# A change to a kernel

A Trainium2 kernel in raw Bass. Each change is traced through the code before it is run; then its result is given, and at the end why.

## The inputs

From the reference program:

~~~python
D_MODEL = 1024
BATCH = 1
SEQ = 512
DEPTH = 1
D_MIX = D_MODEL
D_REC = D_MIX // 2
D_ATT = D_MIX - D_REC
N_LRU_BLOCKS = 8
LRU_BLOCK = D_REC // N_LRU_BLOCKS
LRU_C = 8.0
CONV_WIDTH = 4
HEAD_DIM = 64
N_HEADS = D_ATT // HEAD_DIM
DILATED_PATTERNS = ((128, 1), (512, 4), (2048, 16))
ROPE_THETA = 10000.0
NORM_EPS = 1e-6
NEG_INF = -1e30
D_IN_PROJ = 2 * D_REC + 4 * D_ATT
SPLIT_IDX = (D_REC, 2 * D_REC, 2 * D_REC + D_ATT, 2 * D_REC + 2 * D_ATT, 2 * D_REC + 3 * D_ATT)
GRID_W = 64
CTX_LEN = 256
N_BRANCH = 3
BRANCH_WIDTH = D_MODEL // 2
POOL_WINDOWS = (2, 4, 8, 16)
POOL_GROUPS = len(POOL_WINDOWS)
POOL_GROUP_DIM = BRANCH_WIDTH // POOL_GROUPS
DIFF_HEAD_DIM = 64
DIFF_HEADS = BRANCH_WIDTH // (2 * DIFF_HEAD_DIM)
DIFF_V_DIM = 2 * DIFF_HEAD_DIM
DIFF_QK_WIDTH = DIFF_HEADS * 2 * DIFF_HEAD_DIM
DIFF_V_WIDTH = DIFF_HEADS * DIFF_V_DIM
ROPE_AXIS_FREQS = DIFF_HEAD_DIM // 4
Q_BLOCK = 128
RWKV_HEAD = 64
RWKV_HEADS = BRANCH_WIDTH // RWKV_HEAD
DECAY_LORA = 64
def setup_inputs(seed=0):
    out = dict(first_inputs(seed))
    for name, value in second_inputs(seed + 1).items():
        if name != "x":
            out[name + "_2"] = value
    return out
def setup_inputs(seed=0):
    import zlib
    import numpy as np
    out = dict(_drawn_inputs(seed))
    spreads = {}
    factors = {'conv_b': 3.531,
     'b_rg_a': 8.0,
     'b_rg_x': 8.0,
     'norm1_g_2': 4.24,
     'norm2_g_2': 3.234,
     'pool_scale_2': 3.405,
     'q_norm_g_2': 8.0,
     'k_norm_g_2': 8.0,
     'lambda_qk_2': 4.548,
     'subln_g_2': 27.596,
     'decay_w2_2': 6.55,
     'aaa_a0_2': 2.711,
     'aaa_a2_2': 3.628,
     'k_k_2': 22.417,
     'k_a_2': 3.399,
     'gn_w_2': 43.028,
     'gn_b_2': 64.0}
    for name, (base, spread) in spreads.items():
        noise = np.random.default_rng([zlib.crc32(name.encode()), seed]).standard_normal(out[name].shape)
        drawn = base * np.exp(spread * noise) if base else spread * noise
        out[name] = jnp.asarray(drawn.astype(out[name].dtype))
    for name, factor in factors.items():
        out[name] = (out[name] * factor).astype(out[name].dtype)
    return out
~~~

## The kernel

This version passes the check below. Parts that the changes do not touch are left out, as marked.

~~~python
import math
from contextlib import ExitStack
import numpy as np
import concourse.bass as bass
from concourse import mybir
F = mybir.dt.float32
I32 = mybir.dt.int32
U32 = mybir.dt.uint32
ALU = mybir.AluOpType
ACT = mybir.ActivationFunctionType
AX = mybir.AxisListType.X
D = 1024
S = 512
# ... lines 14 to 19 left out
EPS = 1e-6
# ... lines 21 to 35 left out
CONST_SPEC = [
    ("ident", 128), ("ones", 128), ("blk64", 128), ("perm1", 128), ("perm2", 128), ("tri", 128),
# ... lines 38 to 58 left out
class Count:
    def __init__(self, sem):
        self.sem, self.n, self.at = sem, 0, {}
    def up(self, *name):
        self.n += 16
        self.at[name] = self.n
        return self.sem, 16
    def __getitem__(self, name):
        return self.sem, self.at.get(name if isinstance(name, tuple) else (name,), 0)
class Line:
    def __init__(self, sem, chain):
        self.sem, self.chain, self.at = sem, chain, {}
# ... lines 71 to 73 left out
    def wait_ge(self, *tokens):
        for sem, value in tokens:
            if value > self.seen.get(id(sem), 0):
                self.seen[id(sem)] = value
                self.e.wait_ge(sem, value)
    def then_inc(self, *name):
        if not self.chain:
            self.ins.then_inc(self.sem, 1)
            self.n += 1
        assert self.dry or self.at[name] == self.n, name
        assert not self.dry or name not in self.at, name
        self.at[name] = self.n
        return self
    def mark(self, *name):
        self.at[name] = self.n
    def last(self):
        return self.sem, self.n
    def __getitem__(self, name):
        name = name if isinstance(name, tuple) else (name,)
        return self.sem, self.at.get(name, 0) if self.dry else self.at[name]
# ... lines 94 to 112 left out
    def tt(self, out, a, b, op):
        self.begins()
        return self.ends(self.e.tensor_tensor(out, a, b, op))
    def ts(self, out, a, s1, s2, op0, op1=None):
        self.begins()
        if s2 is None:
            return self.ends(self.e.tensor_scalar(out, a, s1, None, op0))
        return self.ends(self.e.tensor_scalar(out, a, s1, s2, op0, op1))
    def stt(self, out, a, s, b, op0, op1):
        self.begins()
        return self.ends(self.e.scalar_tensor_tensor(out=out, in0=a, scalar=s, in1=b, op0=op0, op1=op1))
# ... lines 124 to 126 left out
    def rec(self, out, a):
        self.begins()
        return self.ends(self.e.reciprocal(out, a))
# ... lines 130 to 132 left out
    def red(self, out, a, op, negate=None):
        self.begins()
        return self.ends(self.e.tensor_reduce(out, a, AX, op, negate=negate))
# ... lines 136 to 150 left out
    def act(self, out, a, func, **kw):
        self.begins()
        return self.ends(self.e.activation(out, a, func, **kw))
    def mm(self, out, lhs, rhs, start, stop):
        return self.ends(self.e.matmul(out, lhs, rhs, start=start, stop=stop))
    def tr(self, out, a, ident):
        return self.ends(self.e.transpose(out, a, ident))
# ... lines 158 to 163 left out
    def take(self, ring, *name):
        i = self.turn.get(ring, 0)
        self.turn[ring] = i + 1
        banks = ring[i % len(ring)]
        banks = banks if isinstance(banks, tuple) else (banks,)
        tokens = [t for b in banks if self.who[b] is not None for t in self.freed.get(self.who[b], ())]
        for b in banks:
            self.who[b] = name
        if len(banks) == 1:
            self.place[name] = self.tile[:, banks[0], :]
        else:
            self.place[name] = self.tile[:, banks[0]:banks[-1] + 1, :].rearrange("p a b -> p (a b)")
        return tokens
    def __getitem__(self, name):
        return self.place[name if isinstance(name, tuple) else (name,)]
    def free(self, token, *name):
        self.freed[name] = (token,)
# ... lines 181 to 195 left out
    def get(self, w, dt=None, **dims):
        a = self.t[:, self.top:self.top + w]
        self.top += w
        assert self.top <= self.n, (self.top, self.n)
        if dt is not None:
            a = a.bitcast(dt)
        if dims:
            names = " ".join(dims)
            a = a.rearrange(f"p ({names}) -> p {names}", **dims)
        return a
def bc(ap, n):
    return ap.unsqueeze(2).broadcast_to([128, ap.shape[1], n])
def bm(ap, n):
    return ap.unsqueeze(1).broadcast_to([128, n, ap.shape[1]])
ALL8 = (0, 1, 2, 3, 4, 5, 6, 7)
MBANK = (7,)
GBANK = (5,)
BRBANK = (0, 1, 3, 4, 5, 7)
LBANK = (0, 1, 2, 3, 4, 5, 6)
# ... lines 215 to 224 stand in the diff
        self.bufs, self.counts = bufs, counts
        self.slot = {c: n % len(bufs) for n, c in enumerate(order)}
        self.before = {c: order[n - len(bufs)] for n, c in enumerate(order) if n >= len(bufs)}
    def buf(self, c):
        return self.bufs[self.slot[c]]
    def count(self, c):
        return self.counts[self.slot[c]]
    def landed(self, c):
        return self.count(c)["w", c]
MAIN_CHUNKS = [0, 1, 2, 3, 6, 7, 8, 9, 10, 11, 4, 5, *range(14, 24), 12, 13, 24, 25, *range(26, 34), *range(40, 45)]
# ... lines 235 to 272 left out
def steps(text):
    for s in text.split():
        name, at = (s.split(".") + [""])[:2]
        yield (name, *map(int, at), *[0] * (3 - len(at)))
def build(nc, T_):
# ... lines 278 to 292 left out
    with ctx:
        A_ = ctx.enter_context(nc.sbuf_tensor("arena", [128, NCOL], F))
        PSUM = ctx.enter_context(nc.psum_tensor("psum", [128, 8, 512], F))
        def sem(n):
            return ctx.enter_context(nc.semaphore(n))
        T, V, A, G, Y = Line(sem("s_pe"), False), Line(sem("s_dve"), True), Line(sem("s_act"), True), \
            Line(sem("s_pool"), True), Line(sem("s_sp"), False)
        ps = Psum(PSUM)
# ... lines 301 to 304 left out
        d_par, d_cst, d_x, d_bias, d_lnc, d_pos, d_wbd, d_na = [
            dma(n) for n in ("par", "cst", "x", "bias", "lnc", "pos", "wbd", "na")]
        d_mod = [dma(f"mod{i}") for i in range(3)]
        d_g1, d_n1, d_n3, d_tb, d_xd, d_br, d_rw, d_gn = [
            dma(n) for n in ("g1", "n1", "n3", "tb", "xd", "br", "rw", "gn")]
# ... lines 310 to 319 left out
        ar = Arena(A_, NCOL - 4096)
# ... lines 321 to 324 left out
        C = {n: cst[:, a:b] for n, (a, b) in CONSTS.items()}
        P = {n: par[:, a:b] for n, (a, b) in COLS.items()}
        ident, ones = C["ident"], C["ones"]
# ... lines 328 to 332 left out
        bias = ar.get(14 * 128)
# ... lines 334 to 356 left out
        ar.top = base + 2048
# ... lines 358 to 361 left out
        PW, lqb, SUB = ar.get(512, g=4, d=128), ar.get(256), ar.get(512)
        mark3 = ar.top
        PP = ar.get(4 * 528, m=4, s=528)
        pt = [ar.get(528) for _ in range(2)]
        B0 = ar.get(2048, m=4, s=512)
        QD, KD, VD = ar.get(2048, m=4, s=512), ar.get(3072, m=4, s=768), ar.get(3072, t=6, s=512)
        tmd = [ar.get(512) for _ in range(4)]
        B1, st2 = ar.get(2048, m=4, s=512), ar.get(64)
        Pm2 = [ar.get(768) for _ in range(2)]
# ... lines 371 to 377 stand in the diff
        YS = ar.get(2048, t=4, s=512)
        W2, A2, G2 = ar.get(512), ar.get(512), ar.get(512)
        mk_top = ar.top
        MK = ar.get(NMASK)
        IRK, COEF, STG, ka1 = ar.get(32, m=4, h=8), ar.get(32, t=4, h=8), ar.get(64), ar.get(4)
        MM = {n: MK[:, a:b] for n, (a, b) in MASKS.items()}
        mark4 = ar.top
        PR, vt, kt = [ar.get(772) for _ in range(2)], [ar.get(768) for _ in range(2)], [ar.get(768) for _ in range(2)]
        m01 = ar.get(16)
        ar.top = mark4
# ... lines 388 to 426 left out
        c4 = lambda n: slice(128 * n, 128 * n + 128)
# ... lines 428 to 431 left out
        ar.top = b01_top
# ... lines 433 to 436 left out
        ar.top = mark2 + 10240
# ... lines 438 to 460 left out
        ar.top = mark2 + 4096
        ht3 = [ar.get(1024) for _ in range(2)]
        tt_ = [ar.get(512) for _ in range(2)]
        ar.top = mark2 + 8192
# ... lines 465 to 467 left out
        ar.top = keep
# ... lines 469 to 478 left out
        ar.top = mark2 + 7168
# ... lines 480 to 505 left out
        def modulation_columns(j):
            T.wait_ge(A["mr", j], d_cst["cst"], *ps.take(ALL8, "mc", j))
            T.tr(ps["mc", j][:, 0:128], mrow[j % 3], ident)
            T.then_inc("mc", j)
        def turn8(name, n, h, ring):
            for half in range(2):
                T.wait_ge(*ps.take(ring, name, n, half))
                b = ps[name, n, half]
                for q in range(4):
                    T.tr(b[:, c4(q)], h[:, c4(4 * half + q)], ident)
                T.then_inc(name, n, half)
        def turn8_act(name, n, dst, i):
            A.wait_ge(T[name, n, 0])
            A.act(dst[:, 0:4, c4(i)], q4(ps[name, n, 0]), ACT.Copy).then_inc(name, n, 0)
# ... lines 520 to 542 left out
        def pre_scalar():
            def row(j):
# ... lines 545 to 547 left out
                A.act(mrow[j % 3], ps["mr", j][:, 0:128], ACT.Copy).then_inc("mr", j)
# ... lines 549 to 552 left out
            for i in range(4):
                A.act(sq1, X[:, i, :], ACT.Square, accum_out=small1[:, i:i + 1])
            A.wait_ge(V["eps"])
            A.act(small1[:, 12:16], small1[:, 0:4], ACT.Sqrt, bias=eps[:, 0:1], scale=1.0 / D).then_inc("sq1")
# ... lines 557 to 562 left out
            for j in (2, 3):
# ... lines 564 to 566 left out
                for k in (4 * j - 7, 4 * j - 5):
                    A.act(HT[:, k, :], HT[:, k, :], ACT.Identity, scale=mods[:, 8 + k:9 + k], bias=mods[:, k:k + 1])
                A.then_inc("ht", j)
        def pre_vector():
# ... lines 571 to 575 left out
            V.zero(eps[:, 0:1], value=EPS)
# ... lines 577 to 583 left out
            V.rec(small1[:, 24:28], small1[:, 12:16])
# ... lines 585 to 591 left out
            for j in (2, 3):
                columns(j)
                o = mods[:, 4 * j:4 * j + 4]
                V.stt(o, o, 1.0, P["npre"][:, 4 * j - 8:4 * j - 4], ALU.add, ALU.mult).then_inc("gmod", j)
# ... lines 596 to 630 left out
        def proj1_scalar():
            for t, (c, m) in enumerate(PROJ1):
                if t == 1:
# ... lines 634 to 637 left out
                    A.act(lw[2], lw[1], ACT.Exp).then_inc("lw2")
# ... lines 639 to 641 left out
                if c == 6:
                    A.act(XA[:, m, 4:516], b, ACT.Copy).then_inc("xa", m)
# ... lines 644 to 646 left out
                elif c == 10:
                    A.wait_ge(V["yan"])
                    A.act(VN[:, m, :], b, ACT.Copy).then_inc("v1", m)
# ... lines 650 to 653 left out
        def proj1_vector():
# ... lines 655 to 677 left out
            for c in (c1, c2, c3):
                V.stt(ang, rk, -c, ang, ALU.mult, ALU.add)
# ... lines 680 to 710 left out
        def ada_vector(j):
            V.wait_ge(T["w", ada_chunk(j)], d_bias["bias"])
# ... lines 713 to 716 left out
            V.tt(mrow[j % 3], ps["ada", j][:, 0:128], bias[:, c4(j - 4)], ALU.add).then_inc("ada", j)
# ... lines 718 to 728 left out
        def lru_gpsimd():
            G.dma(nbb, T_["norm_att"].partition_broadcast(128), d_na.up("na"))
            G.dma(bias, T_["bias"], d_bias.up("bias"))
# ... lines 732 to 751 left out
        def lru_scalar(t):
            m = t - 1
            if 0 <= m < 4:
                r_, i_, a_, s_ = lru_sets[m]
                for j, (bn, dst) in enumerate((("b_a", r_), ("b_x", i_))):
                    A.wait_ge(T["gate", m, j])
                    A.act(dst, ps["gate", m, j], ACT.Sigmoid, bias=P[bn][:, m:m + 1])
                    ps.free(A.last(), "gate", m, j)
                A.wait_ge(V["lw"])
                A.act(a_, r_, ACT.Exp, scale=lw[7][:, m:m + 1])
                A.act(s_, r_, ACT.Tanh, scale=lw[6][:, m:m + 1]).then_inc("th", m)
            m = t - 2
            if 0 <= m < 4:
                s_ = lru_sets[m][3]
                A.wait_ge(V["ms", m])
                A.act(s_, s_, ACT.Sqrt).then_inc("ms", m)
            if t == 8:
                A.wait_ge(V["ya", 3])
                for m in range(4):
                    A.act(squares[m], XC[:, m, :], ACT.Square).then_inc("rsq", m)
            if t == 10:
                A.wait_ge(T["rs"])
                A.act(norm, ps["rs"], ACT.Sqrt, bias=eps[:, 0:1], scale=1.0 / 512).then_inc("rsr")
                ps.free(A.last(), "rs")
        def lru_start_vector():
            V.wait_ge(A["lw2"])
            V.ts(lw[3], lw[2], 2.0, None, ALU.add)
            V.rec(lw[3], lw[3])
# ... lines 780 to 785 left out
            V.stt(lw[5], lw[5], 2.0, lw[2], ALU.mult, ALU.mult)
            V.stt(lw[5], lw[0], 0.0, lw[5], ALU.max, ALU.add)
            V.ts(lw[6], lw[5], 8.0, None, ALU.mult)
            V.ts(lw[7], lw[5], -8.0, None, ALU.mult).then_inc("lw")
        def lru_vector(t):
            cw = P["conv_w"]
            if t < 4:
# ... lines 793 to 795 left out
                for k in (1, 2, 3):
                    V.stt(xc, XA[:, t, 1 + k:513 + k], cw[:, 4 * k + t:4 * k + t + 1], xc, ALU.mult, ALU.add)
                V.then_inc("xc", t)
            m = t - 2
            if 0 <= m < 4:
# ... lines 801 to 803 left out
                V.rec(r_, r_)
                V.stt(s_, s_, 2.0, r_, ALU.mult, ALU.mult).then_inc("ms", m)
# ... lines 806 to 813 left out
            if t == 11:
                V.wait_ge(A["rsr"])
                V.rec(norm, norm)
                for m in range(4):
                    V.stt(XC[:, m, :], XC[:, m, :], P["norm_rec"][:, m:m + 1], norm, ALU.mult, ALU.mult)
                V.then_inc("yan")
        IT1 = [(i, h) for i in range(4) for h in range(8)]
        def att_tensor():
# ... lines 822 to 829 left out
            for x in range(len(IT1) + 3):
                if x + 1 < len(IT1):
                    scores(x + 1)
                if 0 <= x - 2 < len(IT1):
                    i, h = IT1[x - 2]
                    T.wait_ge(A["p1", x - 2], *ps.take(ABANK, "pt1", x - 2))
                    for j in range(i + 1):
                        T.tr(ps["pt1", x - 2][:, c4(j)], Pb[(x - 2) % 3][:, c4(j)], ident)
# ... lines 838 to 852 left out
        def att_gated_tensor(i):
            T.wait_ge(V["yb", i], *ps.take(ABANK if i < 3 else YTBANK, "yt", i))
            for q in range(4):
                T.tr(ps["yt", i][:, c4(q)], YB[i % 2][:, c4(q)], ident)
            T.then_inc("yt", i)
        def att_scalar():
            for x in range(len(IT1) + 3):
                if x < len(IT1):
# ... lines 861 to 866 left out
                    A.act(Pb[x % 3][:, 0:n], Sb[x % 3][:, 0:n], ACT.Exp, bias=st1[:, 56 + x % 3:57 + x % 3],
                          accum_out=st1[:, a:a + 1]).then_inc("p1", x)
                if 0 <= x - 2 < len(IT1):
# ... lines 870 to 873 left out
                    A.act(PTb[(x - 2) % 2][:, 0:n], ps["pt1", x - 2][:, 0:n], ACT.Copy).then_inc("pt1", x - 2)
                    ps.free(A.last(), "pt1", x - 2)
                if x in (11, 19, 27, 34):
                    i = (x - 11) // 8 if x < 34 else 3
                    A.wait_ge(V["yg", i])
                    A.act(sqj, YB[i % 2], ACT.Square, accum_out=st1[:, 40 + i:41 + i])
                if x in (12, 20, 28, 34):
                    i = (x - 12) // 8 if x < 34 else 3
                    A.act(st1[:, 44 + i:45 + i], st1[:, 40 + i:41 + i], ACT.Sqrt, bias=eps[:, 0:1],
                          scale=1.0 / 512).then_inc("yr", i)
# ... lines 884 to 887 left out
        def att_vector():
            V.wait_ge(d_lnc["lnc"], d_na["na"])
            for x in range(len(IT1) + 3):
                if x % 3 == 0 and x:
                    ada_vector(x // 3 + 3)
                if x < len(IT1):
# ... lines 894 to 898 left out
                    V.stt(s[:, 0:n], ps["s1", x][:, 0:n], 0.125, LNC[:, o:o + n], ALU.mult, ALU.add)
                    ps.free(V.last(), "s1", x)
                    V.red(st1[:, 56 + x % 3:57 + x % 3], s[:, 0:n], ALU.max, negate=True).then_inc("m1", x)
                if x % 8 == 0 and x > 15:
                    att_gated_vector((x - 16) // 8)
                if 0 <= x - 3 < len(IT1) and IT1[x - 3][1] == 7:
# ... lines 905 to 907 left out
                    V.rec(ri, st1[:, 8 + 8 * (i % 2):16 + 8 * (i % 2)])
# ... lines 909 to 911 left out
                    V.tt(y.rearrange("p (h d) -> p h d", h=8), b.rearrange("p (h d) -> p h d", h=8), bc(ri, 64), ALU.mult)
# ... lines 913 to 915 left out
                if x in (14, 22, 30, 34):
# ... lines 917 to 919 left out
                    V.rec(st1[:, 48 + i:49 + i], st1[:, 44 + i:45 + i])
                    V.stt(y, y, st1[:, 48 + i:49 + i], nbb, ALU.mult, ALU.mult).then_inc("yb", i)
# ... lines 922 to 969 left out
        def out1_scalar():
            def rms(x, n):
                A.act(sq2, x, ACT.Square, accum_out=nst[:, n:n + 1])
                A.act(nst[:, 16 + n:17 + n], nst[:, n:n + 1], ACT.Sqrt, bias=eps[:, 0:1], scale=1.0 / D).then_inc("nst", n)
            A.wait_ge(T["pv1", 31], V["yb", 3])
            for i in range(4):
# ... lines 976 to 980 left out
                A.act(msb[i % 2][:, 0:512], ps["mix", i, 0], ACT.Copy).then_inc("mix", i)
# ... lines 982 to 991 left out
        def out1_vector():
            def normed(x, n, g, b):
                h, k = ht2[NORMS.index(n) % 2], NORMS.index(n)
                V.wait_ge(A["nst", n])
                V.rec(nst[:, 32 + n:33 + n], nst[:, 16 + n:17 + n])
                if k > 1:
                    V.wait_ge(T["f2", NORMS[k - 2], 1])
                V.stt(h, x, nst[:, 32 + n:33 + n], g, ALU.mult, ALU.mult)
# ... lines 1000 to 1002 left out
            for i in range(4):
# ... lines 1004 to 1012 left out
                V.rec(nst[:, 40 + i:41 + i], nst[:, 24 + i:25 + i])
                V.stt(mx, mx, nst[:, 40 + i:41 + i], G1, ALU.mult, ALU.mult)
                V.tt(X[:, i, :], X[:, i, :], mx, ALU.add).then_inc("x1", i)
                if i == 0:
                    V.wait_ge(d_n1["n1"], d_n3["gs1"])
                    V.stt(gs1, gs1, 1.0, n1, ALU.add, ALU.mult)
                    V.stt(gsc, gsc, 1.0, n1, ALU.add, ALU.mult)
# ... lines 1020 to 1031 left out
        raw_of = {"q": lambda m: tmd[2 * (m % 2)], "k": lambda m: tmd[2 * (m % 2)], "kc": lambda m: KD[:, m, 0:256]}
        sq_of = {"q": lambda m: tmd[2 * (m % 2) + 1], "k": lambda m: tmd[2 * (m % 2) + 1],
                 "kc": lambda m: tmd[2 * (m % 2)][:, 0:256]}
# ... lines 1035 to 1038 left out
        def proj2_gpsimd():
# ... lines 1040 to 1042 left out
            G.dma(SUB, T_["subln"].partition_broadcast(128), d_tb.up("sub"))
# ... lines 1044 to 1046 left out
        def proj2_tensor():
# ... lines 1048 to 1051 left out
            def normed(n, m):
                yield
                w = wide(n)
                T.wait_ge(A["sq", n, m], *ps.take(ALL8, "bs", n, m))
# ... lines 1056 to 1080 left out
        def proj2_scalar():
            def normed(n, m):
# ... lines 1083 to 1088 left out
                A.act(sq_of[n](m), ps["p2", n, m][:, 0:w], ACT.Square).then_inc("sq", n, m)
                yield
                A.wait_ge(T["bs", n, m])
                A.act(sq_of[n](m), ps["bs", n, m][:, 0:w], ACT.Sqrt, bias=eps[:, 0:1], scale=1.0 / 64).then_inc("rt", n, m)
# ... lines 1093 to 1095 left out
            for n, m in TILES2:
                if n == "pool":
                    A.wait_ge(T["p2", n, m], V["pz"])
                    A.act(PP[:, m, 8:520], ps["p2", n, m], ACT.Copy).then_inc("pool", m)
                    ps.free(A.last(), "p2", n, m)
                    late.step()
                    if m == 3:
                        A.wait_ge(V["lq"])
                        A.act(small[:, 42:44], small[:, 40:42], ACT.Exp).then_inc("lq")
                elif n == "v":
                    A.wait_ge(T["p2", n, m])
                    A.act(VD[:, m, :], ps["p2", n, m], ACT.Copy).then_inc("v2", m)
# ... lines 1108 to 1113 left out
        def proj2_vector():
# ... lines 1115 to 1133 left out
            def normed(n, m):
                w, raw, sq = wide(n), raw_of[n](m), sq_of[n](m)
                yield
                V.wait_ge(A["rt", n, m])
                V.rec(sq, sq)
                V.stt(raw, ps["p2", n, m][:, 0:w], P["qn" if n == "q" else "kn"], sq, ALU.mult, ALU.mult).then_inc("nrm", n, m)
# ... lines 1140 to 1143 left out
                o = QD[:, m, :] if n == "q" else KD[:, m, 256:768]
                V.tt(o, raw, RP["cos2"], ALU.mult)
                V.wait_ge(T["rot2", n, m])
                V.tt(sq, ps["rot2", n, m], RP["sin2"], ALU.mult)
                ps.free(V.last(), "rot2", n, m)
                V.tt(o, o, sq, ALU.add).then_inc("qk", n, m)
# ... lines 1150 to 1152 left out
            for n, m in TILES2:
# ... lines 1154 to 1157 left out
                if (n, m) == ("pool", 3):
# ... lines 1159 to 1162 left out
                    V.red(small[:, 40:41], lqb[:, 0:64], ALU.add)
                    V.red(small[:, 41:42], lqb[:, 128:192], ALU.add).then_inc("lq")
                    V.wait_ge(A["lq"])
                    V.tt(lamc, small[:, 42:43], small[:, 43:44], ALU.subtract)
                    V.ts(lamc, lamc, 0.8 - 0.6 * math.exp(0.0), None, ALU.add)
            late.drain()
            V.mark("end2")
        IT2 = [(i, h) for i in range(4) for h in range(4)]
        NX = len(IT2)
        LAM1 = 1.0 - (0.8 - 0.6 * math.exp(0.0))
# ... lines 1173 to 1184 stand in the diff
                    T.wait_ge(W.landed(30), *ps.take(FBANK, "p3", fi))
                for k in ks:
                    T.mm(ps["p3", fi], wk(30)[:, k, c4(fi)], hl(k), k == 0, k == 7)
                if ks[-1] == 7:
                    T.then_inc("p3", fi)
            T.wait_ge(V["end2"], A["end2"])
# ... lines 1191 to 1216 stand in the diff
            out(3)
            T.mark("end3")
# ... lines 1219 to 1261 stand in the diff
                V.wait_ge(T["tb", i])
                V.cp(B1[:, :, c4(i)], q4(ps["tb", i])).then_inc("b1", i)
                ps.free(V.last(), "tb", i)
            for x in range(NX + 5):
                if x < NX:
                    o = 4 * (x % 2)
                    for mp in range(2):
# ... lines 1269 to 1275 stand in the diff
                    V.wait_ge(A["e2", x - 1, 1])
                    V.rec(rc, st2[:, 8 + o:9 + o])
                    V.stt(rc, sum0(*IT2[x - 1]), lamc, rc, ALU.mult, ALU.mult)
# ... lines 1279 to 1298 stand in the diff
        has_c = lambda fi: fi not in (0, 1, 2, 3, 14)
        end3 = lambda: (T["end3"], V["end3"], A["end3"], d_br["b1"], d_xd["x"])
        GJ = [(n, m) for n in range(3) for m in range(8)]
        def gate_load(i):
            n, m, h_ = i // 16, i // 2 % 8, i % 2
            if i > 2:
                Y.wait_ge(T["gw", i - 3])
            src = T_["w"][34 + 2 * n + m // 4, :, 1024 * (m % 4) + 512 * h_:1024 * (m % 4) + 512 * h_ + 512]
            Y.dma(GP3[i % 3].rearrange("p k n -> p (k n)"), src, d_gw[i % 3].up(i))
# ... lines 1308 to 1318 left out
        def proj3_tensor():
            def values(fi):
                for hf in range(2):
                    T.wait_ge(V["sh", fi], *ps.take(ALL8, "vt", fi, hf))
                    for q in range(4 - 2 * hf):
                        T.tr(ps["vt", fi, hf][:, c4(q)], vt[fi % 2][:, c4(4 * hf + q)], ident)
# ... lines 1325 to 1327 left out
            def keys(m):
# ... lines 1329 to 1334 left out
            for c, m, fi in TILES3:
# ... lines 1336 to 1350 left out
                if 4 <= fi < 8:
                    late.pend.append(keys(fi - 4))
# ... lines 1353 to 1356 left out
        def proj3_scalar():
            def values(fi):
                for hf in range(2):
                    n = 4 - 2 * hf
                    A.wait_ge(T["vt", fi, hf])
                    A.act(VR[:, 4 * hf:4 * hf + n, c4(fi - 8)], ps["vt", fi, hf][:, 0:n * 128].rearrange("p (q s) -> p q s", q=n),
                          ACT.Copy)
# ... lines 1364 to 1366 left out
            def keys(m):
                A.wait_ge(V["kk0", m])
                A.act(kt[m % 2], KK[:, m, :], ACT.Square).then_inc("kq", m)
                yield
                for hf, (o, n) in enumerate(((0, 512), (512, 256))):
                    A.wait_ge(T["kb", m, hf])
                    A.act(kt[m % 2][:, o:o + n], ps["kb", m, hf][:, 0:n], ACT.Sqrt, bias=eps[:, 2:3])
# ... lines 1374 to 1377 left out
            for c, m, fi in TILES3:
                if fi > 1:
                    A.wait_ge(V["sh", fi - 2])
                if has_c(fi):
                    A.wait_ge(T["p3c", fi])
                    A.act(PR[fi % 2][:, 1:257], ps["p3c", fi][:, 0:256], ACT.Copy)
# ... lines 1384 to 1386 left out
                A.act(PR[fi % 2][:, 258:770], ps["p3", fi], ACT.Copy).then_inc("p3", fi)
                ps.free(A.last(), "p3", fi)
                if 4 <= fi < 8:
                    g = keys(fi - 4)
# ... lines 1391 to 1399 left out
        def proj3_vector():
            def keys(m):
# ... lines 1402 to 1406 left out
                V.rec(q_, q_)
                V.tt(kc, kc, q_, ALU.mult)
            V.wait_ge(*end3())
            V.tt(IRK, C["ind"].rearrange("p (m h) -> p m h", m=4), bc(P["r_k"], 8), ALU.mult)
# ... lines 1411 to 1417 left out
            for c, m, fi in TILES3:
# ... lines 1419 to 1433 left out
                for dst, o, n in ((dl, 258, 512), (dc, 1, 256)):
                    if dst is not None:
                        V.ts(dst, pr[:, o:o + n], m01[:, fi:fi + 1], None, ALU.mult)
                        V.stt(dst, pr[:, o - 1:o - 1 + n], P["mu0"][:, fi:fi + 1], dst, ALU.mult, ALU.add)
                        V.stt(dst, pr[:, o + 1:o + 1 + n], P["mu1"][:, fi:fi + 1], dst, ALU.mult, ALU.add)
                V.then_inc("sh", fi)
                g = keys(fi - 4)
# ... lines 1441 to 1460 left out
        def gate_scalar(j):
# ... lines 1462 to 1465 left out
            A.act(GO, ps["gt", n, m], ACT.Copy).then_inc("gt", n, m)
# ... lines 1467 to 1469 left out
        rows = lambda i: slice(64 * i, 64 * i + 64)
        h8 = lambda a: a.rearrange("p (h n) -> p h n", h=8)
        cut = lambda i: slice(32 * i, 32 * i + 32)
# ... lines 1473 to 1486 left out
        def finish_tensor(c, ring, n):
# ... lines 1488 to 1495 left out
            for q in range(4):
                T.tr(ps["ft", c][:, c4(q)], YS[:, i, c4(q)], ident)
            T.then_inc("ft", c)
            yield
        def finish_scalar(c, st, n):
# ... lines 1501 to 1503 left out
            A.act(st[:, 16:24], st[:, 8:16], ACT.Sqrt, bias=eps[:, 1:2], scale=1.0 / 64).then_inc("fr", c)
# ... lines 1505 to 1507 left out
            A.act(B2[:, :, c4(c - 2)], q4(ps["ft", c]), ACT.Copy).then_inc("b2", c)
            ps.free(A.last(), "ft", c)
            yield
        def finish_vector(d, n, c, q_, st, y_done):
            i = c - 2
            y = YS[:, i, :]
            y3, y4, q3 = [a.rearrange("p (h d) -> p h d", h=n_) for a, n_ in ((y, 8), (y, 4), (q_, 8))]
            V.wait_ge(T["wa", 0, 5, 1], T["wa", 1, 5, 1])
            V.red(st[:, 0:8], y3, ALU.add)
            V.ts(st[:, 0:8], st[:, 0:8], 1.0 / 64, None, ALU.mult)
            V.tt(y3, y3, bc(st[:, 0:8], 64), ALU.subtract)
# ... lines 1519 to 1521 left out
            V.red(st[:, 8:16], q3, ALU.add).then_inc("fv", c)
            yield
            V.wait_ge(A["fr", c])
            V.rec(st[:, 24:32], st[:, 16:24])
            V.tt(y3, y3, bc(st[:, 24:32], 64), ALU.mult)
            V.wait_ge(d_gn["gn_b_2"])
            V.tt(y4, y4, GW, ALU.mult)
            yield
            V.tt(y4, y4, GBi, ALU.add)
            V.tt(q3, VR[:, c, :].rearrange("p (h d) -> p h d", h=8), bc(COEF[:, i, :], 64), ALU.mult)
# ... lines 1532 to 1538 left out
        def rec_tensor(step, d, n, h_, fin):
# ... lines 1540 to 1562 left out
            elif step in ("kn0", "kn1"):
                j = int(step[2])
                T.wait_ge(V["kb%d" % j, d, n], *ps.take(ring, "kn", d, n, j))
                for m in range(4):
                    T.tr(ps["kn", d, n, j][:, c4(m)], B.KB[:, j, m, :], ident)
# ... lines 1568 to 1611 left out
            elif step == "a":
                p, b = B.halves[h_], ps["x0", d, n, h_]
                T.wait_ge(T["gv", d, n, h_], V["mp", d, 2 * n + h_])
# ... lines 1615 to 1638 left out
            elif step == "y":
                if lat(d, n):
                    T.wait_ge(*ps.take(B.ybank, "y", d, n))
                    b, kept = ps["y", d, n], [B.MP[(2 * n + B.halves[p]) % 4] for p in range(2)]
                    for m in range(4):
# ... lines 1644 to 1646 left out
                        for q in range(2):
                            h, hs = 2 * m + q, slice(128 * m + 64 * q, 128 * m + 64 * q + 64)
# ... lines 1649 to 1666 left out
        def rec_scalar(step, d, n, h_, fin):
            B, c = recs[d], recs[d].order[n]
            if step in ("w", "p1"):
# ... lines 1670 to 1675 left out
                for m in range(4):
                    A.act(dst[:, m, :], ps["wa", d, n, k][:, c4(m)], ACT.Sigmoid, bias=P[b0][:, 4 * d + m:4 * d + m + 1])
                A.then_inc("wa", d, n, k)
                ps.free(A.last(), "wa", d, n, k)
            elif step == "p2":
                A.wait_ge(V["ls", d, n])
                for m in range(4):
                    A.act(B.e2[:, m, :], B.ag[:, m, :], ACT.Identity, scale=P["k_a"][:, m:m + 1], bias=ka1[:, m:m + 1])
                A.then_inc("e2a", d, n)
                if n:
                    A.wait_ge(V["ar", d, n - 1], V["kb0", d, n - 1])
                    if n > 2:
                        A.wait_ge(V["mp", d, 2 * n - 4])
                L8, own_ = B.L.rearrange("p m (c t) -> p (m c) t", c=2), B.Lr[:, :, 1 - d:65 - d]
                A.act(own_, L8, ACT.Exp, scale=-KAPPA)
                A.act(B.ex, B.L, ACT.Exp, scale=KAPPA)
                A.act(B.DD[n % 3].rearrange("p m c -> p (m c)").unsqueeze(2), B.Lr[:, :, 64 * (1 - d):64 * (1 - d) + 1],
                      ACT.Copy).then_inc("e", d, n)
            elif step == "kn":
                for j in range(2):
# ... lines 1696 to 1700 left out
                    A.act(B.KNB[n % 2][:, j, :], ps["kn", d, n, j], ACT.Copy).then_inc("kn", d, n, j)
                    ps.free(A.last(), "kn", d, n, j)
            elif step in ("a", "s"):
# ... lines 1704 to 1712 left out
                for q in range(2):
                    A.act(out[rows(p), q], m4(ps["x0", d, n, h_][rows(p ^ q), 0:256]), ACT.Copy)
                A.then_inc(nm, d, n, h_)
            elif step == "y":
                if lat(d, n) and not second(n):
                    A.wait_ge(T["y", d, n])
                    A.act(YS[:, c - 2, :], ps["y", d, n], ACT.Copy).then_inc("y", c)
# ... lines 1720 to 1751 left out
        def rec_vector(step, d, n, h_, fin):
# ... lines 1753 to 1755 left out
            if step == "ls":
                L, sig, back = flat(B.L), flat(B.sig), slice(None, None, (1, -1)[d])
# ... lines 1758 to 1761 left out
            elif step == "p2":
# ... lines 1763 to 1765 left out
                V.stt(B.ag, B.ag, -1.0, B.part(2, n, c), ALU.mult, ALU.mult)
# ... lines 1767 to 1840 left out
            elif step == "a":
                if (n, h_) == (0, 0):
                    V.wait_ge(G["z", d])
                    V.zero(B.MP[0]).then_inc("mp", d, 0)
            elif step == "m":
# ... lines 1846 to 1849 left out
                if i < 12:
                    V.tt(B.MP[i % 4], m4(ps["x0", d, n, h_][:, 256:512]), B.MP[(i - 1) % 4], ALU.add)
                    ps.free(V.last(), "x0", d, n, h_)
                    V.tt(B.MP[i % 4], B.MP[i % 4], bc(B.DD[n % 3][:, :, B.halves[h_]], 64), ALU.mult).then_inc("mp", d, i)
# ... lines 1854 to 1924 left out
        def merge_vector(last):
            V.wait_ge(*rend(0), *rend(1))
            for j, (n, m) in enumerate(GJ):
                if (n, m) == (2, 0):
# ... lines 1929 to 1937 left out
                    V.stt(GC, GC, 1.0, P["n2c"], ALU.add, ALU.mult)
                    V.cp(SHB, bc(SHC, 128))
                    V.tt(WG, WRT, bc(GC, 36), ALU.mult).then_inc("wg")
# ... lines 1941 to 1956 left out
        def route_tensor():
# ... lines 1958 to 1962 left out
            def out(i, hf, part):
                if part == 0:
                    T.wait_ge(W.landed(43 + hf), *ps.take(SIX, "ow", i, hf))
                for k in range(4 * part, 4 * part + 4):
                    T.mm(ps["ow", i, hf], MG[:, k, c4(i)], wk(43 + hf)[:, k, :], k == 0, k == 7)
                if part:
                    T.then_inc("ow", i, hf)
                    if i == 3:
                        T.mark("w", 43 + hf)
            def turned(i, half):
                T.wait_ge(V["x2", i, half], *ps.take(SIX, "f4", i, half))
                for q in range(4):
                    T.tr(ps["f4", i, half][:, c4(q)], X[:, i, c4(4 * half + q)], ident)
# ... lines 1976 to 2046 left out
        def route_scalar():
            ss = small
            def turned(i, half):
                A.wait_ge(T["f4", i, half])
                A.act(HT[:, 4 * half:4 * half + 4, c4(i)], q4(ps["f4", i, half]), ACT.Copy).then_inc("f4", i, half)
                ps.free(A.last(), "f4", i, half)
            def square(i, hf):
# ... lines 2054 to 2056 left out
                A.act(ht3[i % 2][:, 512 * hf:512 * hf + 512], X[:, i, 512 * hf:512 * hf + 512], ACT.Square, scale=1.0 / 32,
                      accum_out=ss[:, 4 * hf + i:4 * hf + i + 1])
            def rows(i):
                A.wait_ge(V["sb", i])
                for j in range(2):
                    A.act(at_row(i, j), C["place128"], ACT.Identity, scale=Q12[:, i, j:j + 1], bias=P12[:, i, j:j + 1])
                A.then_inc("ar", i)
            A.wait_ge(T["br36"])
            A.act(BR, ps["br36"][:, 0:36], ACT.Copy).then_inc("br36")
            ps.free(A.last(), "br36")
            for i in range(4):
# ... lines 2068 to 2072 left out
                A.then_inc("sq", i)
                turned(i, 1)
                A.wait_ge(V["sm", i])
                A.act(ss[:, 12 + i:13 + i], ss[:, 8 + i:9 + i], ACT.Sqrt).then_inc("ss", i)
                A.wait_ge(V["rs", i])
                A.act(ht3[i % 2], X[:, i, :], ACT.Copy, scale=ss[:, 16 + i:17 + i]).then_inc("h3", i)
            rows(3)
        def gating_scalar():
            A.wait_ge(V["gex"])
            A.act(gex, gex, ACT.Exp).then_inc("gex")
            A.wait_ge(V["dif"])
            A.act(exd, dif, ACT.Exp).then_inc("exd")
# ... lines 2085 to 2093 left out
        def route_vector():
            ss = small
            def out(i, hf):
                xs = X[:, i, hf * 512:(hf + 1) * 512]
                V.wait_ge(T["ow", i, hf])
                V.tt(tt_[hf], ps["ow", i, hf], rowA[:, hf * 512:(hf + 1) * 512], ALU.mult)
                ps.free(V.last(), "ow", i, hf)
                V.wait_ge(d_xb["x"])
                V.tt(xs, xs, tt_[hf], ALU.add).then_inc("x2", i, hf)
            def norm(i):
                V.wait_ge(A["sq", i])
                V.stt(ss[:, 8 + i:9 + i], ss[:, i:i + 1], EPS, ss[:, 4 + i:5 + i], ALU.add, ALU.add).then_inc("sm", i)
                V.wait_ge(A["ss", i])
                V.rec(ss[:, 16 + i:17 + i], ss[:, 12 + i:13 + i]).then_inc("rs", i)
            def group(i):
                V.wait_ge(T["rt", i], A["br36"])
                V.stt(GP[:, i, 0:4], ps["rt", i][:, 0:4], ss[:, 16 + i:17 + i], BR[:, 0:4], ALU.mult, ALU.add)
                V.stt(LG, ps["rt", i][:, 4:36], ss[:, 16 + i:17 + i], BR[:, 4:36], ALU.mult, ALU.add)
# ... lines 2112 to 2117 left out
            def expert(i):
# ... lines 2119 to 2127 left out
                V.stt(COL[:, i, :], H64[:, i, :], -NP / 2.0, EF[:, i, :], ALU.mult, ALU.add)
# ... lines 2129 to 2131 left out
            def place(i):
# ... lines 2133 to 2135 left out
                V.red(R12[:, i, :].unsqueeze(2), prod, ALU.add)
# ... lines 2137 to 2140 left out
                V.stt(P0[:, i, :], at_row(i, 1), M0[:, i, 1:2], P0[:, i, :], ALU.mult, ALU.add).then_inc("p0", i)
# ... lines 2142 to 2159 left out
        def gating_vector():
            V.ts(pg.unsqueeze(2), GM[:, :, 0:1], -1.0, None, ALU.mult)
            V.tt(gex, GP[:, :, 0:4], bc(pg, 4), ALU.add).then_inc("gex")
# ... lines 2163 to 2326 left out
        def experts_tensor(T, V, A, ps, W_, xg, n, over_slots=lambda p: None):
# ... lines 2328 to 2345 left out
        def experts_vector(T, V, A, ps, n, first, yo, over_slots=iter(()), gating=lambda: None):
# ... lines 2347 to 2381 left out
        def experts_scalar(T, V, A, ps, n, gating=lambda: None):
# ... lines 2383 to 2390 left out
            def back(p):
# ... lines 2392 to 2394 left out
                A.act(ACT_T, q4(ps["eb", p]), ACT.Copy).then_inc("act", p)
# ... lines 2396 to 2613 left out
def chunks(i):
# ... lines 2615 to 2621 left out
    at = 0
# ... lines 2623 to 2659 left out
def constants():
# ... lines 2661 to 2667 left out
    s2 = (p // 32) * 32 + (p % 32 + 16) % 32
# ... lines 2669 to 2693 left out
        before = (t < s) if d == 0 else (t > s)
# ... lines 2695 to 2747 left out
~~~

## The check

Each version is built for the chip and then run in the instruction-level simulator with its race detector on. The run must end, and the outputs must be finite and agree with the reference within bounds. A version can fail by a data race, a semaphore race, a deadlock, NaN or inf, wrong values, a read of memory that it has not written, or a refusal by the build. The simulator fills memory that was never written with NaN and refuses most reads of bytes that still belong to an earlier tile.

## Change 1, to the kernel above

~~~diff
--- before.py
+++ after.py
@@ -215,10 +215,10 @@
 ABANK = (1, 2, 3, 4, 0)
 OBANK = (5, 6)
 YTBANK = (2,)
-SPAIR = ((0, 1), (2, 3))
-TPAIR = ((4, 5),)
-YBANK = (6,)
-XBANK = (7,)
+STRIO = ((0, 1, 2), (3, 4, 5))
+TBANK = (6,)
+YBANK = (7,)
+XBANK = (2, 3, 4, 5)
 FBANK = (0, 1)
 class Stream:
     def __init__(self, bufs, counts, order):
@@ -371,7 +371,8 @@
         over = Arena(A_, mark3 + 4 * 528 + 2 * 528 + 2048, mark3)
         Pm = [[over.get(768) for _ in range(2)] for _ in range(2)] + [Pm2]
         AT = [over.get(768) for _ in range(2)]
-        ATN = [tmd[0], tmd[1]]
+        ATN = [tmd[0], tmd[1], tmd[3], ar.get(512)]
+        st4 = ar.get(64)
         ar.top = mark2
         R, K, VR = ar.get(2048, m=4, s=512), ar.get(3072, m=4, s=768), ar.get(3072, t=6, s=512)
         WL, AL, SG, KK = ar.get(768), ar.get(768), ar.get(512), ar.get(3072, m=4, s=768)
@@ -1173,12 +1174,12 @@
         def diff_gpsimd():
             G.wait_ge(V["b1", 3])
             G.dma(brd[1], B1.rearrange("p m s -> p (m s)"), d_br.up("b1"))
-        sum0 = lambda i, h: st2[:, 44 + 4 * (i % 2) + h:45 + 4 * (i % 2) + h]
+        sum0 = lambda i, h: st4[:, 16 + 4 * i + h:17 + 4 * i + h]
         def diff_tensor():
             def out(i):
                 T.wait_ge(V["yd", i], *ps.take(XBANK, "tb", i))
                 for q in range(4):
-                    T.tr(ps["tb", i][:, c4(q)], ATN[i % 2][:, c4(q)], ident)
+                    T.tr(ps["tb", i][:, c4(q)], ATN[i][:, c4(q)], ident)
                 T.then_inc("tb", i)
             def entry(fi, ks):
                 if ks[0] == 0:
@@ -1191,26 +1192,32 @@
             for x in range(NX + 3):
                 if x < NX:
                     i, h = IT2[x]
-                    for mp in range(2):
-                        T.wait_ge(*ps.take(SPAIR, "s2", x, mp))
-                        b, r = ps["s2", x, mp], slice(64 * mp, 64 * mp + 64)
-                        T.mm(b[:, 0:512], QD[r, h, c4(i)], KD[r, h, 0:512], True, True)
-                        T.mm(b[:, 512:768], QD[r, h, c4(i)], KD[r, h, 512:768], True, True).then_inc("s2", x, mp)
+                    T.wait_ge(*ps.take(STRIO, "s2", x))
+                    for mp, at, keys in ((0, 0, slice(0, 512)), (1, 768, slice(0, 256)), (1, 1024, slice(256, 768)), (0, 512, slice(512, 768))):
+                        r = slice(64 * mp, 64 * mp + 64)
+                        T.mm(ps["s2", x][:, at:at + keys.stop - keys.start], QD[r, h, c4(i)], KD[r, h, keys], True, True)
+                        if keys.stop == 768:
+                            T.then_inc("s2", x, mp)
                 if 0 <= x - 2 < NX:
-                    T.wait_ge(V["mix2", x - 2], *ps.take(TPAIR, "pt2", x - 2))
-                    for j in range(6):
-                        T.tr(ps["pt2", x - 2][:, c4(j)], Pm[(x - 2) % 3][0][:, c4(j)], ident)
-                    T.then_inc("pt2", x - 2)
+                    T.wait_ge(V["mix2", x - 2], *ps.take(TBANK, "ptl", x - 2))
+                    for j in range(3):
+                        T.tr(ps["ptl", x - 2][:, c4(j)], Pm[(x - 2) % 3][0][:, c4(j)], ident)
+                    T.then_inc("ptl", x - 2)
                 if 0 <= x - 3 < NX:
                     i, h = IT2[x - 3]
                     if h == 0:
                         T.wait_ge(*ps.take(YBANK, "o2", i))
-                    T.wait_ge(A["pt2", x - 3])
+                    T.wait_ge(A["pth", x - 3])
                     for j in range(6):
                         T.mm(ps["o2", i][:, c4(h)], AT[(x - 3) % 2][:, c4(j)], VD[:, j, c4(h)], j == 0, j == 5)
                     T.then_inc("pv2", x - 3)
-                if x % 4 == 1 and x >= 9:
-                    out((x - 9) // 4)
+                if 0 <= x - 2 < NX:
+                    T.wait_ge(*ps.take(TBANK, "pth", x - 2))
+                    for j in range(3, 6):
+                        T.tr(ps["pth", x - 2][:, c4(j - 3)], Pm[(x - 2) % 3][0][:, c4(j)], ident)
+                    T.then_inc("pth", x - 2)
+                if x >= NX:
+                    out(x - NX)
                 if x > NX:
                     entry(0, range(0, 4) if x == NX + 1 else range(4, 8))
             entry(1, range(8))
@@ -1219,43 +1226,39 @@
         def diff_scalar():
             A.wait_ge(T["end2"], V["end2"], d_br["b0"])
             for x in range(NX + 4):
+                if 0 <= x - 2 < NX:
+                    A.wait_ge(T["ptl", x - 2])
+                    if x > 3:
+                        A.wait_ge(T["pv2", x - 4])
+                    A.act(AT[(x - 2) % 2][:, 0:384], ps["ptl", x - 2][:, 0:384], ACT.Copy)
+                    ps.free(A.last(), "ptl", x - 2)
                 if x < NX:
                     o, i = 4 * (x % 2), IT2[x][0]
                     for mp in range(2):
                         total = (sum0(*IT2[x]), st2[:, 8 + o:9 + o])[mp]
                         A.wait_ge(V["m2", x, mp])
                         if x > 2:
-                            A.wait_ge(T["pt2", x - 3])
-                        if IT2[x][1] == 0 and i > 1:
-                            A.wait_ge(V["yv", i - 2])
-                        A.act(Pm[x % 3][mp], ps["s2", x, mp][:, 0:768], ACT.Exp, bias=st2[:, o + mp:o + mp + 1],
+                            A.wait_ge(T["pth", x - 3])
+                        A.act(Pm[x % 3][mp], ps["s2", x][:, 768 * mp:768 * mp + 768], ACT.Exp, bias=st2[:, o + mp:o + mp + 1],
                               accum_out=total).then_inc("e2", x, mp)
-                        ps.free(A.last(), "s2", x, mp)
+                    ps.free(A.last(), "s2", x)
                 if 0 <= x - 2 < NX:
-                    A.wait_ge(T["pt2", x - 2])
-                    if x > 3:
-                        A.wait_ge(T["pv2", x - 4])
-                    A.act(AT[(x - 2) % 2], ps["pt2", x - 2][:, 0:768], ACT.Copy).then_inc("pt2", x - 2)
-                    ps.free(A.last(), "pt2", x - 2)
+                    A.wait_ge(T["pth", x - 2])
+                    A.act(AT[(x - 2) % 2][:, 384:768], ps["pth", x - 2][:, 0:384], ACT.Copy).then_inc("pth", x - 2)
+                    ps.free(A.last(), "pth", x - 2)
                 if 0 <= x - 3 < NX and IT2[x - 3][1] == 3:
                     i = IT2[x - 3][0]
-                    y, sq = ATN[i % 2], tmd[2]
+                    y, sq = ATN[i], tmd[2]
                     A.wait_ge(T["pv2", x - 3])
-                    if i > 0:
-                        A.wait_ge(V["yv", i - 1])
-                    if i > 1:
-                        A.wait_ge(T["tb", i - 2])
                     A.act(y, ps["o2", i], ACT.Copy)
                     ps.free(A.last(), "o2", i)
                     for q in range(4):
-                        A.act(sq[:, c4(q)], y[:, c4(q)], ACT.Square, accum_out=st2[:, 32 + q:33 + q])
+                        A.act(sq[:, c4(q)], y[:, c4(q)], ACT.Square, accum_out=st4[:, 4 * i + q:4 * i + q + 1])
                     A.mark("y2", i)
-                if 0 <= x - 4 < NX and IT2[x - 4][1] == 3:
+                if x - 4 in (7, 15):
                     i = IT2[x - 4][0]
                     A.wait_ge(V["yv", i])
-                    if i > 0:
-                        A.wait_ge(V["yd", i - 1])
-                    A.act(st2[:, 36:40], st2[:, 52:56], ACT.Sqrt, scale=1.0 / 128).then_inc("yd", i)
+                    A.act(st4[:, 44 + 4 * i:52 + 4 * i], st4[:, 28 + 4 * i:36 + 4 * i], ACT.Sqrt, scale=1.0 / 128).then_inc("yd", i)
             A.mark("end3")
         def diff_vector():
             def out(i):
@@ -1269,7 +1272,7 @@
                         V.wait_ge(T["s2", x, mp])
                         if x > 1:
                             V.wait_ge(A["e2", x - 2, mp])
-                        V.red(st2[:, o + mp:o + mp + 1], ps["s2", x, mp][:, 0:768], ALU.max, negate=True).then_inc("m2", x, mp)
+                        V.red(st2[:, o + mp:o + mp + 1], ps["s2", x][:, 768 * mp:768 * mp + 768], ALU.max, negate=True).then_inc("m2", x, mp)
                 if 0 <= x - 1 < NX:
                     o, p = 4 * ((x - 1) % 2), Pm[(x - 1) % 3]
                     rc = st2[:, 16 + o:17 + o]
@@ -1279,20 +1282,22 @@
                     V.stt(p[0], p[1], rc, p[0], ALU.mult, ALU.subtract).then_inc("mix2", x - 1)
                 if 0 <= x - 4 < NX and IT2[x - 4][1] == 3:
                     i = IT2[x - 4][0]
-                    s4 = st2[:, 44 + 4 * (i % 2):48 + 4 * (i % 2)]
+                    s4 = st4[:, 16 + 4 * i:20 + 4 * i]
                     V.wait_ge(A["y2", i])
                     V.tt(s4, s4, s4, ALU.mult)
-                    V.stt(st2[:, 52:56], s4, 128.0 * EPS, st2[:, 32:36], ALU.mult, ALU.add).then_inc("yv", i)
-                if 0 <= x - 5 < NX and IT2[x - 5][1] == 3:
+                    V.stt(st4[:, 32 + 4 * i:36 + 4 * i], s4, 128.0 * EPS, st4[:, 4 * i:4 * i + 4], ALU.mult, ALU.add).then_inc("yv", i)
+                if x - 5 in (7, 15):
                     i = IT2[x - 5][0]
-                    y = ATN[i % 2]
-                    y4 = y.rearrange("p (h d) -> p h d", h=4)
+                    r8 = st4[:, 44 + 4 * i:52 + 4 * i]
                     V.wait_ge(A["yd", i])
-                    V.rec(st2[:, 40:44], st2[:, 36:40])
-                    V.tt(y4, y4, bc(st2[:, 40:44], 128), ALU.mult)
-                    V.stt(y, y, -LAM1, SUB, ALU.mult, ALU.mult).then_inc("yd", i)
-                if x % 4 == 2 and x >= 10:
-                    out((x - 10) // 4)
+                    V.rec(r8, r8)
+                    for n in (i - 1, i):
+                        y = ATN[n]
+                        y4 = y.rearrange("p (h d) -> p h d", h=4)
+                        V.tt(y4, y4, bc(st4[:, 48 + 4 * n:52 + 4 * n], 128), ALU.mult)
+                        V.stt(y, y, -LAM1, SUB, ALU.mult, ALU.mult).then_inc("yd", n)
+                if NX < x < NX + 4:
+                    out(x - NX - 1)
             out(3)
             V.mark("end3")
         TILES3 = [(30 + fi // 4, fi % 4, fi) for fi in range(15)]
~~~

### Trace

1. Hunks in order.
 - Rings: SPAIR and TPAIR go. STRIO is (0,1,2),(3,4,5), TBANK is 6, YBANK moves to 7, and XBANK becomes (2,3,4,5).
 - Arena: ATN becomes four buffers (tmd[0], tmd[1], tmd[3], a new 512), plus a new st4 of 64 columns.
 - sum0: moves to st4[16+4i+h].
 - diff_tensor: scores are packed in three banks, the transposes split into "ptl" and "pth" on bank 6, and out(i) is called at x >= NX.
 - diff_scalar: copies are split around the exp, several waits are removed, and the Sqrt is batched at x-4 in (7,15).
 - diff_vector: max reads the packed scores, the normalisation is batched at x-5 in (7,15), and out moves to NX < x < NX+4.

2. Score placement. mp 0 occupies columns 0:768 and mp 1 columns 768:1536. The four matmuls write 0:512 (bank 0), 768:1024 (bank 1, upper half), 1024:1536 (bank 2) and 512:768 (bank 1, lower half). None crosses a bank. All use start True on disjoint columns; the Trainium skill's PSUM page says first_mm clears bits and leaves data, and nothing accumulates afterwards, so the second bank-1 write leaves the first intact.

3. Increments. `if keys.stop == 768` is true for the third matmul (mp 1) and the fourth (mp 0). V waits `T["s2", x, mp]` with mp 0 first, and that is the later value. Hence V starts only when all four have written, and PE no longer writes bank 1.

4. Does bank 1 meet two readers? A's exp for mp 0 starts after `V["m2", x, 0]` and reads 0:768, which includes bank 1 columns 512:768. V meanwhile runs the max for mp 1 over 768:1536, whose first 256 columns are in bank 1. No wait separates them. The PSUM page counts reads against reads as a collision on the same bank and quadrant. V's bank-1 part comes first in its stream (256/0.96, about 267 ns), while A's comes after 512 elements (about 427 ns). The two probably miss each other in time; whether the detector flags two unordered reads is not shown. This stays open as a possible fault.

5. Freeing scores. `ps.free(A.last(), "s2", x)` follows the mp 1 exp, which itself waited for both maxima. s2 for x=2 takes (0,1,2) and waits for that token. Closed.

6. Bank 6 alternation, middle trip x=5. T issues s2 5, then ptl 3 after the free of pth 2 (A trip 4), then pv 2 after A["pth",2], then pth 3 after the free of ptl 3. A trip 5 starts with the ptl 3 copy, which needs T pv2 1 (T trip 4), then exp 5, which needs m2 5 and T["pth",2] (T trip 4), then the pth 3 copy. V trip 5 does m2 5, then mix2 4 after e2 4. No cycle. At x=2, ptl 0 needs mix2 0 from V trip 1, which needs e2 0. Closed.

7. AT halves. pv waits only `A["pth", x - 3]`, a later A instruction than the ptl copy on the same counted line, so both halves are covered. The overwrite in trip x waits pv2 x-4, the previous user of that slot. Pm[x % 3] overwrite waits pth x-3, which follows ptl x-3 on PE. Fine.

8. st4 ranges. Squares use 0:16, sums 16:32, yv 32:48. For i=1, Sqrt reads 32:40 and writes 48:56; for i=3 it reads 40:48 and writes 56:64. r8 is the written range, and bc uses 48+4n: n=0 gives 48, n=3 gives 60. Every column is written before use, and the width of 64 suffices. ATN has one buffer per i and st4 has its own columns per i, so dropping the yv and tb reuse waits removes no needed order.

9. Arena. Growth is 576 columns above Pm2. NCOL and the starting top are left out, so the total cannot be formed. The `over` arena holds 6*768 = 4608 within 5216 and is unchanged.

10. When does V produce yd? `if x - 5 in (7, 15)` fires at x=12 with i = IT2[7][0] = 1, giving yd 0 and yd 1; and at x=20 with i = IT2[15][0] = 3, giving yd 2 and yd 3. The loop is range(NX+5) = range(21), so x=20 is its last trip.

11. When does T produce tb? `if x >= NX: out(x - NX)` gives out(0) at x=16, out(1) at 17, out(2) at 18, and out(3) after the loop. Each begins with `T.wait_ge(V["yd", i], ...)`. out(2) needs V's trip 20.

12. When does V consume tb? `if NX < x < NX + 4: out(x - NX - 1)` gives out(0) at 17, out(1) at 18, out(2) at 19. out(2) starts with `V.wait_ge(T["tb", 2])`. Is T past tb 2 by then? T is held in trip 18 at V["yd",2], an increment of V's trip 20, behind V's own wait in trip 19. V is one in-order queue, so trip 20 cannot run before trip 19's wait is met.

13. Could another increment release either side? T's semaphore counts T's increments only; the value for tb 2 comes after pth 15, pv2 15 and tb 1, and is reached only by the tb 2 transposes themselves. V's semaphore is likewise raised by V alone, and yd 2 lies beyond the copy of out(2). Nor does seen skip the wait, since the value is higher than any seen before. Before the change V called out(2) at x=18, with yd 2 issued at x=16, so the order held. With the batch, it does not.

14. Bank side of out: tb 0 to tb 3 take 2, 3, 4, 5, freed by s2 14 and s2 15; entry 0 and entry 1 take banks 0 and 1 from s2 14. No trouble, apart from entry(0, 4..7) in trip 18 being stuck behind out(2).

15. Weighing. The cycle of V trip 19 on T's tb 2 and T trip 18 on V's yd 2 is certain on every schedule. The bank-1 read pair of step 4 comes earlier in time but is only possible, both accesses being reads. The forecast is a hang in the differential-attention tail.

Verdict before the run: it deadlocks (chance of passing: 3 in 100).

### Result

The version failed with a data race.

~~~text
PsumBankConflict: PSUM bank conflict (core 0): PE WRITE(psum) and the earlier PE WRITE(psum) both use PSUM bank 1, partitions 0-31, and nothing orders them: the earlier instruction is PE instruction #1354 and engine PE is only synchronized with PE instructions through #1352. PSUM collision: two Tensor Engine matmuls from different row tiles (stationary operands at SBUF partitions 64 and 0, tiling mode 64x128) write the same PSUM bank quadrant (partitions 0-127 and 0-127) without ordering. The PE array runs different row tiles of one tiling mode concurrently; on trn2 this is NRT error 1004 (PSUM_COLLISION) at 4 or more fp32 columns per matmul and silently wrong sums at 1-2 columns.
Prior Instruction I-1609 :  PE Matmult out=[dt.float32@psum_set+768:[[4096, 128], [1, 256]]] in=[dt.float32@arena_set+3685172:[[57024, 64], [1, 256]], dt.float32@arena_set+3683124:[[57024, 64], [1, 128]]] start_tensor_calc=True stop_tensor_calc=True tile_size=(64, 128) tile_position=(64, 0) 
Current Instruction I-1611 :  PE Matmult out=[dt.float32@psum_set+512:[[4096, 128], [1, 256]]] in=[dt.float32@arena_set+36148:[[57024, 64], [1, 256]], dt.float32@arena_set+33588:[[57024, 64], [1, 128]]] start_tensor_calc=True stop_tensor_calc=True tile_size=(64, 128) tile_position=(0, 0)  update:S[s_pe]++1
~~~

## Trying a fix

The message names two writes to PSUM bank 1: columns 768:1024 (I-1609, stationary rows at partition 64) and 512:768 (I-1611, partition 0). In the packed score loop these are the second and fourth matmuls, mp 1 and mp 0, and nothing separates them. Disjoint columns do not help: different row tiles may run together. The STRIO packing brought this in. The fourth matmul can wait for the third one's increment, which also covers the second; separate banks would need four per score and undo the packing. The packing also leaves V's mp 1 maximum unordered with A's mp 0 exp on bank 1. Separately, V's trip 19 waits for tb 2, which needs yd 2 from V's trip 20: steps 4 and 12 show these two.

~~~diff
--- before.py
+++ after.py
@@ -1196,4 +1196,6 @@
                     for mp, at, keys in ((0, 0, slice(0, 512)), (1, 768, slice(0, 256)), (1, 1024, slice(256, 768)), (0, 512, slice(512, 768))):
                         r = slice(64 * mp, 64 * mp + 64)
+                        if at == 512:
+                            T.wait_ge(T["s2", x, 1])
                         T.mm(ps["s2", x][:, at:at + keys.stop - keys.start], QD[r, h, c4(i)], KD[r, h, keys], True, True)
                         if keys.stop == 768:
@@ -1237,5 +1239,5 @@
                     for mp in range(2):
                         total = (sum0(*IT2[x]), st2[:, 8 + o:9 + o])[mp]
-                        A.wait_ge(V["m2", x, mp])
+                        A.wait_ge(V["m2", x, 1])
                         if x > 2:
                             A.wait_ge(T["pth", x - 3])
@@ -1297,6 +1299,7 @@
                         V.tt(y4, y4, bc(st4[:, 48 + 4 * n:52 + 4 * n], 128), ALU.mult)
                         V.stt(y, y, -LAM1, SUB, ALU.mult, ALU.mult).then_inc("yd", n)
-                if NX < x < NX + 4:
+                if NX < x < NX + 3:
                     out(x - NX - 1)
+            out(2)
             out(3)
             V.mark("end3")
~~~

PE now reaches the second bank-1 writer only after the third matmul has completed, and its awaited increment is already issued, so no cycle arises. Both exps follow both maxima, whose own waits reach back only to trip x - 2. V copies tb 2 after trip 20, when yd 2 exists. The remaining risk is the 576 new arena columns, which may meet a left-out buffer, or an ordering lost with the removed waits; both look less likely than a pass. Chance of passing: 84 in 100.

The patched version passed the check.

The run confirms that the three patched places together pass; the patched version was not run on a chip, and no hunk was tested alone. The patch cures the fault and keeps the packing. The PE wait also covers the third matmul, in bank 2. The mp 0 exp no longer overlaps the mp 1 maximum.

## Why change 1 failed

The deciding rule is on the Trainium skill's PSUM page: different row tiles may not access one PSUM bank at the same time, and software must order them. Queue order is not enough. The old kernel gave each mp its own pair from `SPAIR`, so no bank was shared between row tiles. A chip can be harmed if the two run together: each of the two named matmuls writes 256 fp32 columns, and the message gives the error from 4 columns up.

The trace in hindsight. Step 2 went wrong. It placed mp 0 and mp 1 in bank 1 correctly, then closed on the accumulate bits: "the second bank-1 write leaves the first intact". It assumed that two writes from PE need no ordering and never looked at row tiles. The line `r = slice(64 * mp, 64 * mp + 64)` decides the case on the first trip. Step 3 looked only at when V may read.

The cycle of steps 10 to 13 follows from the printed code, but the run stopped before it, so no run showed it. It comes after all the scores, so ranking it first was also wrong. The patched version does not have it: V's `out(2)` now follows trip 20.

Step 4's pair of reads is a real hazard by the PSUM page. Timing estimates do not order it, and "only possible" undersold it. The failing run does not report it, and the patched version orders it.

To carry over. When a change packs outputs of matmuls of one tiling mode whose stationary operands start at different partitions (here 0 and 64, with 64 rows each) into one PSUM bank quadrant, look for a completion wait or an explicit drain between them: disjoint columns and PE queue order do not protect them.
